# Rescheduling the SSM side work of layer 0 (lag products, masked copies, stores, parameter reload), double-buffering the turned B weights, and reordering layer-1 loads and the start of the output projection

A Trainium2 kernel in raw Bass, reviewed for correctness before it was run.

## The reference

~~~python
import math
import jax, jax.numpy as jnp
from jax import lax
import numpy as np
D_MODEL = 1024
BATCH = 1
SEQ = 256
DEPTH = 2
CTX_LEN = 256
GRID_W = 64
W_FOURIER = D_MODEL // 2
N_FOURIER_GROUPS = 4
W_SSM = D_MODEL // 2
SSM_GROUP = 16
N_SSM_GROUPS = W_SSM // SSM_GROUP
SSM_STATE = 64
DT_MIN = 1e-3
DT_MAX = 1e-1
D_FF = ((8 * D_MODEL // 3 + 255) // 256) * 256
N_EXPERTS = 8
TOP_K = 2
D_FF_EXPERT = 7 * D_MODEL // 2
N_DENSE = (DEPTH + 1) // 2
N_MOE = DEPTH // 2
OFF_SSM = W_FOURIER
OFF_GA = W_FOURIER + W_SSM
OFF_GB = OFF_GA + D_MODEL
IN_COLS = OFF_GB + D_MODEL
EPS = 1e-6
POS_BASE = 10000.0
kernel_name = 'fourier_s5_gated_moe_diffusion_block'
def rmsnorm(x, g):
    xf = x.astype(jnp.float32)
    y = xf * lax.rsqrt(jnp.mean(xf * xf, axis=-1, keepdims=True) + EPS)
    return (y * g.astype(jnp.float32)).astype(x.dtype)
def sincos_2d(rows, dim, dtype):
    t = jnp.arange(rows * GRID_W)
    r = (t // GRID_W).astype(jnp.float32)
    col = (t % GRID_W).astype(jnp.float32)
    quarter = dim // 4
    omega = 1.0 / (POS_BASE ** (jnp.arange(quarter, dtype=jnp.float32) / quarter))
    ar = r[:, None] * omega
    ac = col[:, None] * omega
    return jnp.concatenate([jnp.sin(ar), jnp.cos(ar), jnp.sin(ac), jnp.cos(ac)], axis=-1).astype(dtype)
def adaln(cond, w_mod, b_mod):
    return jnp.split(jax.nn.silu(cond) @ w_mod + b_mod, 6, axis=-1)
def fourier_mix(u):
    b, n, _ = u.shape
    ug = u.reshape(b, n, N_FOURIER_GROUPS, W_FOURIER // N_FOURIER_GROUPS).astype(jnp.float32)
    y = jnp.fft.fft2(ug, axes=(1, 3), norm='ortho').real
    return y.reshape(b, n, W_FOURIER).astype(u.dtype)
def zoh_discretise(a_re, a_im, log_dt, b_re, b_im):
    lam = lax.complex(a_re.astype(jnp.float32), a_im.astype(jnp.float32))
    dt = jnp.exp(log_dt.astype(jnp.float32))[:, None]
    lam_dt = lam * dt
    lam_bar = jnp.exp(lam_dt)
    b_mat = lax.complex(b_re.astype(jnp.float32), b_im.astype(jnp.float32))
    b_bar = ((lam_bar - 1.0) / lam)[..., None] * b_mat
    return lam_dt, lam_bar, b_bar
def _scan_op(e1, e2):
    a1, b1 = e1
    a2, b2 = e2
    return a1 * a2, a2 * b1 + b2
def diag_scan(bu, lam_bar, lam_dt, h0):
    n = bu.shape[1]
    a = jnp.broadcast_to(lam_bar, bu.shape)
    _, h = lax.associative_scan(_scan_op, (a, bu), axis=1)
    if h0 is not None:
        steps = jnp.arange(1, n + 1, dtype=jnp.float32)[:, None, None]
        h = h + jnp.exp(lam_dt[None] * steps)[None] * h0[:, None]
    return h
def s5_branch(u_ctx, u_lat, a_re, a_im, log_dt, b_re, b_im, c_re, c_im, d_skip, need_ctx):
    dtype = u_lat.dtype
    def groups(u):
        return u.reshape(u.shape[0], u.shape[1], N_SSM_GROUPS, SSM_GROUP).astype(jnp.float32)
    uc = groups(u_ctx)
    ul = groups(u_lat)
    d = d_skip.astype(jnp.float32).reshape(N_SSM_GROUPS, SSM_GROUP)
    y_lat = d * ul
    y_ctx = d * uc
    for direction in range(2):
        rev = direction == 1
        flip = (lambda t: jnp.flip(t, axis=1)) if rev else (lambda t: t)
        lam_dt, lam_bar, b_bar = zoh_discretise(a_re[direction], a_im[direction], log_dt[direction],
                                                b_re[direction], b_im[direction])
        c_mat = lax.complex(c_re[direction].astype(jnp.float32), c_im[direction].astype(jnp.float32))
        bu_c = jnp.einsum('blgh,gph->blgp', flip(uc).astype(jnp.complex64), b_bar)
        h_c = diag_scan(bu_c, lam_bar, lam_dt, None)
        bu_l = jnp.einsum('blgh,gph->blgp', flip(ul).astype(jnp.complex64), b_bar)
        h_l = diag_scan(bu_l, lam_bar, lam_dt, h_c[:, -1])
        y_lat = y_lat + flip(jnp.einsum('blgp,ghp->blgh', h_l, c_mat).real)
        if need_ctx:
            y_ctx = y_ctx + flip(jnp.einsum('blgp,ghp->blgh', h_c, c_mat).real)
    def finish(y):
        return jax.nn.gelu(y).reshape(y.shape[0], y.shape[1], W_SSM).astype(dtype)
    return (finish(y_ctx) if need_ctx else None), finish(y_lat)
def merge_branches(p, y_s, w_four, w_glu_a, w_glu_b, w_out):
    g_a = jax.nn.sigmoid(p[..., OFF_GA:OFF_GB])
    g_b = jax.nn.sigmoid(p[..., OFF_GB:])
    y_a = fourier_mix(p[..., :OFF_SSM]) @ w_four
    y_b = (y_s @ w_glu_a) * jax.nn.sigmoid(y_s @ w_glu_b)
    return (g_a * y_a + g_b * y_b) @ w_out
def token_mixer(a_ctx, a_lat, w_in, w_four, a_re, a_im, log_dt, b_re, b_im, c_re, c_im,
                d_skip, w_glu_a, w_glu_b, w_out, need_ctx):
    p_lat = a_lat @ w_in
    if need_ctx:
        p_ctx = a_ctx @ w_in
        s_ctx = p_ctx[..., OFF_SSM:OFF_GA]
    else:
        p_ctx = None
        s_ctx = a_ctx @ w_in[:, OFF_SSM:OFF_GA]
    y_ctx, y_lat = s5_branch(s_ctx, p_lat[..., OFF_SSM:OFF_GA], a_re, a_im, log_dt,
                             b_re, b_im, c_re, c_im, d_skip, need_ctx)
    out_lat = merge_branches(p_lat, y_lat, w_four, w_glu_a, w_glu_b, w_out)
    out_ctx = merge_branches(p_ctx, y_ctx, w_four, w_glu_a, w_glu_b, w_out) if need_ctx else None
    return out_ctx, out_lat
def swiglu(t, w_gate, w_up, w_down):
    return (jax.nn.silu(t @ w_gate) * (t @ w_up)) @ w_down
def moe_swiglu(t, w_router, b_router, w_gate, w_up, w_down):
    b, n, d = t.shape
    tok = t.reshape(b * n, d)
    logits = (tok @ w_router).astype(jnp.float32) + b_router.astype(jnp.float32)
    top_v, top_i = lax.top_k(logits, TOP_K)
    top_w = jax.nn.softmax(top_v, axis=-1)
    combine = jnp.sum(jax.nn.one_hot(top_i, N_EXPERTS, dtype=jnp.float32) * top_w[..., None], axis=1)
    combine = combine.astype(tok.dtype)
    out = jnp.zeros_like(tok)
    for e in range(N_EXPERTS):
        out = out + combine[:, e:e + 1] * swiglu(tok, w_gate[e], w_up[e], w_down[e])
    return out.reshape(b, n, d)
def channel_mixer(l, t, ffn_w_gate, ffn_w_up, ffn_w_down,
                  moe_w_router, moe_b_router, moe_w_gate, moe_w_up, moe_w_down):
    i = l // 2
    if l % 2 == 0:
        return swiglu(t, ffn_w_gate[i], ffn_w_up[i], ffn_w_down[i])
    return moe_swiglu(t, moe_w_router[i], moe_b_router[i], moe_w_gate[i], moe_w_up[i], moe_w_down[i])
def setup_inputs(seed: int = 0) -> dict:
    key = jax.random.key(seed)
    ks = jax.random.split(key, 32)
    f32 = jnp.float32
    def nrm(k, shape, scale):
        return scale * jax.random.normal(k, shape, f32)
    G, P, H = N_SSM_GROUPS, SSM_STATE, SSM_GROUP
    a_im_init = math.pi * jnp.arange(P, dtype=f32)
    return {
        'x': nrm(ks[0], (BATCH, SEQ, D_MODEL), 1.0),
        'c': nrm(ks[1], (BATCH, D_MODEL), 1.0),
        'ctx': nrm(ks[2], (BATCH, CTX_LEN, D_MODEL), 1.0),
        'c_ctx': nrm(ks[3], (D_MODEL,), 1.0),
        'w_mod': nrm(ks[4], (DEPTH, D_MODEL, 6 * D_MODEL), 0.5 * D_MODEL ** -0.5),
        'b_mod': nrm(ks[5], (DEPTH, 6 * D_MODEL), 0.02),
        'norm1_g': 1.0 + nrm(ks[6], (DEPTH, D_MODEL), 0.02),
        'norm2_g': 1.0 + nrm(ks[7], (DEPTH, D_MODEL), 0.02),
        'w_in': nrm(ks[8], (DEPTH, D_MODEL, IN_COLS), D_MODEL ** -0.5),
        'w_four': nrm(ks[9], (DEPTH, W_FOURIER, D_MODEL), W_FOURIER ** -0.5),
        'ssm_a_re': -0.5 + nrm(ks[10], (DEPTH, 2, G, P), 0.01),
        'ssm_a_im': a_im_init + nrm(ks[11], (DEPTH, 2, G, P), 0.01),
        'ssm_log_dt': jax.random.uniform(ks[12], (DEPTH, 2, G), f32, math.log(DT_MIN), math.log(DT_MAX)),
        'ssm_b_re': nrm(ks[13], (DEPTH, 2, G, P, H), (2 * H) ** -0.5),
        'ssm_b_im': nrm(ks[14], (DEPTH, 2, G, P, H), (2 * H) ** -0.5),
        'ssm_c_re': nrm(ks[15], (DEPTH, 2, G, H, P), (2 * P) ** -0.5),
        'ssm_c_im': nrm(ks[16], (DEPTH, 2, G, H, P), (2 * P) ** -0.5),
        'ssm_d': nrm(ks[17], (DEPTH, W_SSM), 1.0),
        'w_glu_a': nrm(ks[18], (DEPTH, W_SSM, D_MODEL), W_SSM ** -0.5),
        'w_glu_b': nrm(ks[19], (DEPTH, W_SSM, D_MODEL), W_SSM ** -0.5),
        'w_out': nrm(ks[20], (DEPTH, D_MODEL, D_MODEL), D_MODEL ** -0.5),
        'ffn_w_gate': nrm(ks[21], (N_DENSE, D_MODEL, D_FF), D_MODEL ** -0.5),
        'ffn_w_up': nrm(ks[22], (N_DENSE, D_MODEL, D_FF), D_MODEL ** -0.5),
        'ffn_w_down': nrm(ks[23], (N_DENSE, D_FF, D_MODEL), D_FF ** -0.5),
        'moe_w_router': nrm(ks[24], (N_MOE, D_MODEL, N_EXPERTS), D_MODEL ** -0.5),
        'moe_b_router': nrm(ks[25], (N_MOE, N_EXPERTS), 0.01),
        'moe_w_gate': nrm(ks[26], (N_MOE, N_EXPERTS, D_MODEL, D_FF_EXPERT), D_MODEL ** -0.5),
        'moe_w_up': nrm(ks[27], (N_MOE, N_EXPERTS, D_MODEL, D_FF_EXPERT), D_MODEL ** -0.5),
        'moe_w_down': nrm(ks[28], (N_MOE, N_EXPERTS, D_FF_EXPERT, D_MODEL), D_FF_EXPERT ** -0.5),
        'final_g': 1.0 + nrm(ks[29], (D_MODEL,), 0.02),
    }
def reference(x, c, ctx, c_ctx, w_mod, b_mod, norm1_g, norm2_g, w_in, w_four,
              ssm_a_re, ssm_a_im, ssm_log_dt, ssm_b_re, ssm_b_im, ssm_c_re, ssm_c_im, ssm_d,
              w_glu_a, w_glu_b, w_out, ffn_w_gate, ffn_w_up, ffn_w_down,
              moe_w_router, moe_b_router, moe_w_gate, moe_w_up, moe_w_down, final_g):
    rows = x.shape[1] // GRID_W
    h = x + sincos_2d(rows, D_MODEL, x.dtype)[None]
    z = ctx
    for l in range(DEPTH):
        need_ctx = l < DEPTH - 1
        sh1, sc1, g1, sh2, sc2, g2 = [m[:, None, :] for m in adaln(c, w_mod[l], b_mod[l])]
        csh1, csc1, cg1, csh2, csc2, cg2 = adaln(c_ctx, w_mod[l], b_mod[l])
        a_lat = rmsnorm(h, norm1_g[l]) * (1.0 + sc1) + sh1
        a_ctx = rmsnorm(z, norm1_g[l]) * (1.0 + csc1) + csh1
        o_ctx, o_lat = token_mixer(a_ctx, a_lat, w_in[l], w_four[l],
                                   ssm_a_re[l], ssm_a_im[l], ssm_log_dt[l],
                                   ssm_b_re[l], ssm_b_im[l], ssm_c_re[l], ssm_c_im[l], ssm_d[l],
                                   w_glu_a[l], w_glu_b[l], w_out[l], need_ctx)
        h = h + g1 * o_lat
        f_lat = rmsnorm(h, norm2_g[l]) * (1.0 + sc2) + sh2
        h = h + g2 * channel_mixer(l, f_lat, ffn_w_gate, ffn_w_up, ffn_w_down,
                                   moe_w_router, moe_b_router, moe_w_gate, moe_w_up, moe_w_down)
        if need_ctx:
            z = z + cg1 * o_ctx
            f_ctx = rmsnorm(z, norm2_g[l]) * (1.0 + csc2) + csh2
            z = z + cg2 * channel_mixer(l, f_ctx, ffn_w_gate, ffn_w_up, ffn_w_down,
                                        moe_w_router, moe_b_router, moe_w_gate, moe_w_up, moe_w_down)
    return rmsnorm(h, final_g)
_drawn_inputs = setup_inputs
def setup_inputs(seed=0):
    import zlib
    import numpy as np
    out = dict(_drawn_inputs(seed))
    spreads = {}
    factors = {'ctx': 64.0,
     'c_ctx': 64.0,
     'norm1_g': 8.0,
     'norm2_g': 3.573,
     'ssm_a_re': 64.0,
     'ssm_a_im': 43.576,
     'ssm_log_dt': 46.744,
     'ssm_b_re': 46.864,
     'ssm_b_im': 42.56,
     'ssm_c_re': 59.64,
     'ssm_c_im': 46.112,
     'moe_b_router': 4.614,
     'final_g': 8.531}
    for name, (base, spread) in spreads.items():
        noise = np.random.default_rng([zlib.crc32(name.encode()), seed]).standard_normal(out[name].shape)
        drawn = base * np.exp(spread * noise) if base else spread * noise
        out[name] = __import__('jax').numpy.asarray(drawn.astype(out[name].dtype))
    for name, factor in factors.items():
        out[name] = (out[name] * factor).astype(out[name].dtype)
    return out
~~~

## The kernel before

This version passed the check below.

Parts that the change does not touch are left out, as marked.

~~~python
from contextlib import ExitStack
import numpy as np
import concourse.bass as bass
from concourse import mybir
F32 = mybir.dt.float32
F32R = mybir.dt.float32r
I32 = mybir.dt.int32
U32 = mybir.dt.uint32
ALU = mybir.AluOpType
ACT = mybir.ActivationFunctionType
AX = mybir.AxisListType
P = 128
D = 1024
KD = D // P
CTX = 256
SEQ = 256
NT = CTX + SEQ
DEPTH = 2
WF = 512
MB = WF // P
CHUNK = 8
NCH = NT // CHUNK
ST = 64
SG = 16
FF = 2816
FB = FF // P
PARTS = (12, 10)
NE = 8
FE = 3584
FCH = FE // 512
EPS = 1e-6
RING = 3
MRING = 3
SLOT = 4096
PLACES = KD // 2 * (SEQ // 64 + 64)
NLAG = 2 * CHUNK - 1
GW = NLAG * SG
ADA_TILES = 12 * DEPTH
MOD_BATCH = (4, 8, 12, ADA_TILES)
FFN_MOD = 12
ITS = 2 * MB
HALF_C = NCH // 2
C_ID, C_ONE, C_SEL, C_E16, C_MC = 0, 128, 256, 264, 280
C_FIRST = 282
C_TRI, C_IOTA, C_CS, C_CN, C_SN = 282, 410, 666, 922, 1434
C_N = 1946
# ... lines 47 to 76 left out
def program(nc, a, out, bps, cks, gds, uds, yds):
    top = ExitStack()
    with top:
        def sem(name):
            return top.enter_context(nc.semaphore(name))
        def sb(stack, name, shape, dt=F32):
            return stack.enter_context(nc.sbuf_tensor(name, shape, dt))
        ps = top.enter_context(nc.psum_tensor("ps", [P, 8, 512], F32))
# ... lines 85 to 108 left out
        params_in = sem("params_in")
        landed = [sem(f"landed{i}") for i in range(RING)]
        dve_step = sem("dve_step")
        act_step = sem("act_step")
        silu_c_ready = sem("silu_c_ready")
        mod_bank_zero = sem("mod_bank_zero")
        mod_rows_done = sem("mod_rows_done")
        mod_rows_taken = sem("mod_rows_taken")
        mod_cols_done = sem("mod_cols_done")
        mod_cols_taken = sem("mod_cols_taken")
        bbar_ready = sem("bbar_ready")
        powers_made = sem("powers_made")
        bw_stored = sem("bw_stored")
        c_made = sem("c_made")
        b_masked = sem("b_masked")
        cw_stored = [sem(f"cw_stored{i}") for i in range(2)]
        lags_done = sem("lags_done")
        g_made = sem("g_made")
        g_stored = sem("g_stored")
        u_stored = sem("u_stored")
        pack_in = sem("pack_in")
        toep_in = sem("toep_in")
        y_stored = [sem(f"y_stored{i}") for i in range(2)]
        ys_in = sem("ys_in")
        sq_ready = sem("sq_ready")
# ... lines 134 to 145 left out
        scan_step = sem("scan_step")
        mix_ready = sem("mix_ready")
        out_ready = sem("out_ready")
        out_stored = sem("out_stored")
# ... lines 150 to 215 left out
            ffn_tiles += [("ffn_down" + str(part), 0, n) for n in range(4)]
        def mods(*ts):
            return [("mod", 0, t) for t in ts]
        stream = mods(0, 1, 2, 3) + [("w_in", 0, 1)] + mods(4) + [("w_in", 0, 2)] + mods(5) + [("w_in", 0, 3), ("pack", 0, 0)]
        stream += mods(6) + [("w_in", 0, 0)] + mods(7) + [("w_in", 0, 4)] + mods(8) + [("w_in", 0, 5)] + mods(9)
        stream += [("ck", 0, 0), ("toep", 0, 0), ("ck", 0, 1), ("w_four", 0, 0)] + mods(10)
        stream += [("ys", 0, 0), ("ys", 0, 1), ("w_glu_b", 0, 0)] + mods(11) + [("w_glu_a", 0, 0)]
        stream += [("w_out", 0, 0), ("w_out", 0, 1)]
        for i, key in enumerate(ffn_tiles):
            stream += [key] + (mods(FFN_MOD + i - 1) if 0 < i <= ADA_TILES - FFN_MOD else [])
        stream += [("w_in", 1, 1), ("w_in", 1, 0), ("bp", 1, 0), ("pack", 1, 0), ("bp", 1, 1)]
        stream += [("w_in", 1, n) for n in (2, 3, 4, 5)]
        stream += [("toep", 1, 0), ("ck", 1, 0), ("ck", 1, 1), ("w_four", 1, 0), ("ys", 1, 0), ("ys", 1, 1)]
        stream += [("w_glu_b", 1, 0), ("w_glu_a", 1, 0), ("w_out", 1, 0), ("w_out", 1, 1)]
        moves = stream
        stream = [k for k in stream if k[0] not in ("pack", "toep", "ys")]
        stream_at = {k: i for i, k in enumerate(stream)}
        last_use = {}
        for l in range(DEPTH):
            last_use.update({("w_in", l, 1): ("u", l, 3), ("w_in", l, 0): ("f", l, 3),
                             ("w_in", l, 2): ("ga", l, 3), ("w_in", l, 3): ("ga", l, 7),
                             ("w_in", l, 4): ("gb", l, 3), ("w_in", l, 5): ("gb", l, 7),
                             ("w_four", l, 0): ("ya", l, 7), ("w_glu_b", l, 0): ("glub", l, 7),
                             ("w_glu_a", l, 0): ("glua", l, 7), ("w_out", l, 0): ("out", l, 3),
                             ("w_out", l, 1): ("out", l, 7)})
            last_use.update({("bp", l, h): ("E", l, 2 * h + 1, 1) for h in range(2)})
            last_use.update({("ck", l, mh): ("Y", l, mh, 1) for mh in range(2)})
            for n in range(FB // 2):
                last_use[("ffn_gu", l, n)] = ("up", l, 2 * n + 1)
# ... lines 245 to 252 left out
        def tile_src(key):
            n, l, i = key
            if n == "mod":
                return a["w_mod"][i]
            if n in ("w_in", "w_out"):
                return a[n][l, i]
            if n in ("w_four", "w_glu_a", "w_glu_b"):
                return a[n][l]
            if n[:3] == "ffn":
                return a[n][i]
            if n == "bp":
                return bps[i]
            return cks[l * 2 + i]
        lows = ExitStack()
        aTl = sb(lows, "aTl", [P, KD, NT], F32R)
        ringl = [sb(lows, f"ringl{i}", [P, SLOT], F32R) for i in range(RING)]
        lows.close()
        early = ExitStack()
        aT = sb(early, "aT", [P, KD, NT])
        ring = [sb(early, f"ring{i}", [P, SLOT]) for i in range(RING)]
        silu_c = sb(early, "silu_c", [P, KD, 2])
        silu4 = sb(early, "silu4", [P, KD, 4, 8])
        mid = ExitStack()
        mix = ExitStack()
        zt = sb(mix, "zt", [P, CHUNK, 2, 32])
        lam1 = sb(mix, "lam1", [P, 2, 2 * 32])
        wv = sb(mix, "wv", [P, 2, 2 * 32])
        raw = sb(mix, "raw", [P, 2, 2, 32, SG])
        tmp = sb(mix, "tmp", [P, 32 * SG])
        work1 = ExitStack()
        CW1 = sb(work1, "CW1", [P, 2, 4, (CHUNK + 1) * SG])
        LB1 = sb(work1, "LB1", [P, 4, 2, 32])
        Gs1 = sb(work1, "Gs1", [P, 2, GW])
        work1.close()
        BP0 = sb(mix, "BP0", [P, 2, 4, P])
        BWs = sb(mix, "BWs", [P, 4, 2, P])
        G = sb(mix, "G", [P, KD, NT])
        pack = sb(mix, "pack", [P, MB, NT])
        GR = sb(mix, "GR", [P, 2 * SLOT])
        G2 = GR[:, 0:SLOT].rearrange("p (k t) -> p k t", k=KD)
        R3 = GR[:, SLOT:2 * SLOT]
        Q = R3.rearrange("p (a m c) -> p a m c", a=4, m=4)
        par = ExitStack()
        zi = sb(par, "zi", [P, 2, 2 * 32])
        ldt = sb(par, "ldt", [P, 2 * 32])
        zs = sb(par, "zs", [P, 14, 2 * 32])
        zint = sb(par, "zint", [P, 2 * 32], I32)
        par.close()
        uF = sb(mix, "uF", [P, MB, NT])
        prep = ExitStack()
        BP1 = sb(prep, "BP1", [P, 2, 4, P])
        prep.close()
        H = sb(mix, "H", [P, NCH + 1, 2, 32])
        work = ExitStack()
        CW0 = sb(work, "CW0", [P, 2, 4, (CHUNK + 1) * SG])
        LB0 = sb(work, "LB0", [P, 4, 2, 32])
        Gs0 = sb(work, "Gs0", [P, 2, GW])
        work.close()
        stage = sb(mix, "stage", [P, MB, NT])
        sc1 = sb(mix, "sc1", [P, 2, 32])
        sc2 = sb(mix, "sc2", [P, 2, 32])
        mix.close()
        BPs, CWs, LBs, Gss = [BP0, BP1], [CW0, CW1], [LB0, LB1], [Gs0, Gs1]
        pack4 = pack[:].rearrange("p m (g c) -> p m g c", g=8)
        sg = sb(mid, "sg", [P, 2, NT])
        ffn_whole = ExitStack()
        hid = sb(ffn_whole, "hid", [P, max(PARTS), NT])
        ffn_whole.close()
        ffn = ExitStack()
        hidl = sb(ffn, "hidl", [P, max(PARTS), NT], F32R)
        hidh = sb(ffn, "hidh", [P, max(PARTS), NT], F32R)
        FWH = [sb(ffn, f"FWH{i}", [P, SLOT], F32R) for i in range(2)]
        aTh = sb(ffn, "aTh", [P, KD, NT], F32R)
        ffn.close()
        mid.close()
        early.close()
        moe = ExitStack()
        XGh = sb(moe, "XGh", [P, KD, 2 * P], F32R)
        XGl = sb(moe, "XGl", [P, KD, 2 * P], F32R)
        hTh = sb(moe, "hTh", [P, 2, 4, P], F32R)
        hTl = sb(moe, "hTl", [P, 2, 4, P], F32R)
        mring = [sb(moe, f"mring{i}", [P, SLOT]) for i in range(MRING)]
        WH = [sb(moe, f"WH{i}", [P, SLOT], F32R) for i in range(2)]
        WL = [sb(moe, f"WL{i}", [P, SLOT], F32R) for i in range(2)]
# ... lines 337 to 349 left out
        S = sb(moe, "S", [P, 2, 2 * P], F32R)
# ... lines 351 to 395 left out
        MISC = len(misc_order)
        FIRST = 5
        FTOK_BANK = (0, 1, 2, 4)
        TILES = len(moe_order)
        HALF = SLOT // 2
# ... lines 401 to 430 left out
        def _(sp):
            sp.dma_start(silu_c[:], a["cT"]).then_inc(cond_in, 16)
            sp.dma_start(con[:, 0:C_FIRST], a["con"][:, 0:C_FIRST]).then_inc(con_in, 16)
            def ring_load(key):
                n = stream_at[key]
                if n == 1:
                    for t, name in ((bmod, "bmod"), (gains, "gains")):
                        sp.dma_start(t[:], a[name]).then_inc(vectors_in, 16)
                if n == RING + 2:
                    sp.dma_start(raw[:].rearrange("p a r c h -> p (a r c h)"), a["bc"][0]).then_inc(raw_in, 16)
                    sp.dma_start(con[:, C_FIRST:C_N], a["con"][:, C_FIRST:C_N]).then_inc(inputs_in, 16)
                    for t, name in ((dskip, "dskip"), (wrt, "wrt"), (brt, "brt")):
                        sp.dma_start(t[:], a[name]).then_inc(inputs_in, 16)
                if key[0] == "bp":
                    sp.wait_ge(bw_stored, 16 * 4 * (key[2] + 1))
                if key[0] == "ck":
                    for b in range(2):
                        sp.wait_ge(cw_stored[b], 16 * (4 * key[1] + 2 * (key[2] + 1)))
                if n >= RING:
                    before = stream[n - RING]
                    if before[0] == "mod":
                        sp.wait_ge(mod_rows_done, before[2] + 1)
                    else:
                        _, done, _, at, _ = place(last_use[before])
                        sp.wait_ge(done, at + 1)
                src = tile_src(key)
                sp.dma_start(ring[n % RING][:, 0:src.shape[-1]], src).then_inc(landed[n % RING], 16)
# ... lines 458 to 529 left out
        def _(act):
# ... lines 531 to 552 left out
                    act.wait_ge(mod_cols_done, t // 4)
                nc.scalar.activation(mrow[:], ps[:, 2, :], ACT.Copy).then_inc(mod_rows_taken, 1)
            def masked(l, n):
                b = n % 2
                c0 = 8 * (n // 2) + 4 * (n % 2)
                act.wait_ge(bbar_ready, l + 1)
                if l == 0 and n == 0:
                    act.wait_ge(u_stored, 16 * 4)
                if l == 1 and n == 0:
                    for mh in range(2):
                        act.wait_ge(y_stored[mh], 16 * CHUNK)
                if l == 1 and n == 1:
                    act.wait_ge(bw_stored, 16 * ITS)
                if n >= 2:
                    act.wait_ge(lags_done, ITS * l + n - 1)
                for c in range(2):
                    nc.scalar.activation(LBs[b][:].rearrange("p g r (c h) -> p c r g h", c=2)[:, c],
                                         raw[:, 0, :, c0:c0 + 4, :], ACT.Copy,
                                         scale=con[:, C_MC + c:C_MC + c + 1]).then_inc(b_masked, 1)
            def turned(l, n):
                mh, q = n // 4, n % 4
                if l == 1 and n:
                    act.wait_ge(bw_stored, 16 * n)
                for r in range(2):
                    bank, free = arrived(act, ("turn", l, n, r))
                    dst = GR[:, SLOT * mh + D * q:SLOT * mh + D * q + D] if l == 0 else BWs[:].rearrange("p g r c -> p (g r c)")
                    nc.scalar.activation(dst.rearrange("p (g r c) -> p r g c", g=4, r=2)[:, r],
                                         bank.rearrange("p (g c) -> p g c", g=4), ACT.Copy).then_inc(free, 1)
                if l == 1:
                    for r in range(2):
                        taken(act, ("turn", l, n, r))
                    act.dma_start(bps[mh][:, D * q:D * q + D], BWs[:].rearrange("p g r c -> p (g r c)"))\
                        .then_inc(bw_stored, 16)
            def store_reads(l, n):
                b = n % 2
                o = 0 if n % 2 == 0 else SG
                act.wait_ge(c_made, ITS * l + n + 1)
                act.dma_start(cks[2 * l + n // 4][:, D * (n % 4):D * (n % 4) + D].rearrange("p (a c) -> p a c", a=8),
                              CWs[b][:].rearrange("p r g c -> p (r g) c")[:, :, o:o + P]).then_inc(cw_stored[b], 16)
            def store_lags(l, mh):
                act.wait_ge(g_made, 2 * l + mh + 1)
                act.dma_start(gds[l, 2 * mh:2 * mh + 2].rearrange("m p c -> p m c"), Gss[mh][:]).then_inc(g_stored, 16)
            def stage_u(l, m):
                key = ("u", l, m)
                bank, free = arrived(act, key)
                if l == 1 and m == 0:
                    act.wait_ge(cw_stored[0], 16 * ITS)
                    act.wait_ge(g_stored, 16 * 4)
                nc.scalar.activation(stage[:, m, :].rearrange("p (j c) -> p j c", j=CHUNK),
# ... lines 602 to 604 left out
            def stage_y(l, mh):
                n = NCH - HALF_C * l
                for c in range(2):
# ... lines 608 to 611 left out
                    if mh == 0 and c == 0 and l == 1:
                        act.wait_ge(u_stored, 16 * 8)
                    dst = stage[:].rearrange("p m t -> p (m t)")[:, 16 * n * mh:16 * n * mh + 16 * n]
                    nc.scalar.activation(dst.rearrange("p (g c n) -> p c g n", c=2, n=n)[:, c],
                                         bank.rearrange("p (g n) -> p g n", n=NCH)[:, :, HALF_C * l:NCH],
                                         ACT.Gelu_apprx_tanh).then_inc(free, 1)
            mod_rows(0)
            mod_rows(1)
            def root(k, l, n):
                bank, free = arrived(act, (k, l, n))
                rows = slice(ST if (l, n) == (1, 1) else 0, P)
                nc.scalar.activation(rms[rows, 0:P], bank[rows, 0:P], ACT.Sqrt, scale=1.0 / D,
                                     bias=epst[rows, 0:1]).then_inc(free, 1)
            def evac(key, dst, func=ACT.Copy, cols=NT):
                bank, free = arrived(act, key)
                nc.scalar.activation(dst, bank[:, 0:cols], func).then_inc(free, 1)
            def weights_high(i):
                if i >= len(ffn_tiles):
# ... lines 630 to 650 left out
            for l in range(DEPTH):
                t0 = CTX * l
                n = NT - t0
                root("ss", l, 0)
                if l == 0:
# ... lines 656 to 662 left out
                if l == 0:
                    for k in range(4):
                        evac(("ga", l, k), G[:, k, t0:NT], ACT.Sigmoid, n)
                        turned(0, 2 * k)
                        turned(0, 2 * k + 1)
                        if k == 1:
                            mod_rows(5)
                    masked(0, 0)
                    masked(0, 1)
                    for k in range(4, 8):
                        evac(("ga", l, k), G[:, k, t0:NT], ACT.Sigmoid, n)
                        if k == 5:
                            mod_rows(6)
                for m in range(4):
                    evac(("f", l, m), uF[:, m, t0:NT], cols=n)
                    if l == 0 and m == 1:
                        mod_rows(7)
                for m in range(4):
                    for t in range(2 * l, 4):
                        evac(("dft1", l, m, t), Q[:, t, m, :], cols=2 * P)
                for m in range(4):
                    for s in range(l, 2):
                        evac(("dft2", l, m, s), uF[:, m, s * 256:s * 256 + 256], cols=256)
                if l == 1:
                    for m in range(8):
                        evac(("ga", l, m), G[:, m, t0:NT], ACT.Sigmoid, n)
                if l == 0:
                    mod_rows(8)
                for m in range(8):
                    if l == 0 and m == 3:
                        store_lags(0, 0)
                    evac(("gb", l, m), G2[:, m, t0:NT], ACT.Sigmoid, n)
                    if l == 0 and m < 4:
                        for i in range(2 * m, 2 * m + 2):
                            store_reads(0, i)
                        for i in range(2 * m + 2, 2 * m + 4):
                            if i < ITS:
                                masked(0, i)
                    if l == 0 and m == 4:
                        store_lags(0, 1)
                        act.wait_ge(b_masked, 2 * ITS)
                        act.dma_start(raw[:].rearrange("p a r c h -> p (a r c h)"), a["bc"][1]).then_inc(raw_in, 16)
                    if l == 0 and m == 5:
                        mod_rows(9)
                stage_y(l, 0)
                stage_y(l, 1)
                if l == 0:
                    for m in range(8):
                        turned(1, m)
                    mod_rows(10)
                for m in range(8):
                    if l == 0 and m >= 4:
                        masked(1, m - 4)
                        store_reads(1, m - 4)
                    evac(("glub", l, m), aT[:, m, t0:NT], ACT.Sigmoid, n)
                if l == 0:
                    mod_rows(11)
                    act.wait_ge(mix_ready, 8)
                    weights_high(0)
                    for k in range(4, 8):
                        masked(1, k)
                        store_reads(1, k)
                    for mh in range(2):
                        store_lags(1, mh)
                    weights_high(1)
                root("ss", l, 1)
                shift(l, 1)
                if l == 0:
                    ahead = 2
                    for part, size in enumerate(PARTS):
                        m0 = part * PARTS[0]
                        for m in range(m0, m0 + size):
                            if m - m0 >= 2:
                                taken(act, ("up", l, m - 2))
                            evac(("gate", l, m), sg[:, m % 2, :], ACT.Silu)
                            if m > m0:
                                hidden_high(m - 1, m0)
# ... lines 740 to 757 left out
            def split(t, buf, x, halves=(0, 1)):
# ... lines 759 to 761 left out
                for h in halves:
                    o = slice(HALF * h, HALF * h + HALF)
                    nc.scalar.activation(WH[buf][:, o], mring[t % MRING][:, o], ACT.Copy).then_inc(high_done, 1)
            def take_high(pas, i, what, dst, par=0):
                b, _, u = misc_use(pas, i, what, par)
                act.wait_ge(misc_done, u + 1)
                nc.scalar.activation(dst, ps[:, 6 + b, :], ACT.Copy).then_inc(misc_high, 1)
            def take_weights(pas, i, par, to):
                b, _, u = misc_use(pas, i, ("W", 0), par)
# ... lines 771 to 828 left out
        def _(dve):
            V = nc.vector
# ... lines 831 to 841 left out
            BIG = 12582912.0
            def exp_to(dst, x, n, r, w, ti, cols):
                c = slice(0, cols)
                link(V.tensor_scalar(n[:, c], x, -87.0, 88.0, ALU.max, ALU.min))
# ... lines 846 to 935 left out
            def tables(l):
# ... lines 937 to 957 left out
                dve.wait_ge(bbar_ready, l + 1)
            def spread(l, n, which, dst, ks):
                c0 = 8 * (n // 2) + 4 * (n % 2)
                cnt_ = len(ks)
# ... lines 962 to 967 left out
                x1, x2 = (v[:, 0:4 * cnt_ * SG].rearrange("p (g k h) -> p g k h", g=4, h=SG) for v in (tmp, rms))
                V.tensor_tensor(dst[0], lam_r, v_r, ALU.mult)
                V.tensor_tensor(dst[1], lam_r, v_i, ALU.mult)
                V.tensor_tensor(x1, lam_i, v_i, ALU.mult)
                link(V.tensor_tensor(x2, lam_i, v_r, ALU.mult))
                V.tensor_tensor(dst[0], dst[0], x1, ALU.subtract)
                if which == 0:
                    return V.tensor_tensor(dst[1], dst[1], x2, ALU.add)
                return V.scalar_tensor_tensor(dst[1], x2, -1.0, dst[1], ALU.mult, ALU.subtract)
            def in_powers(l, n):
                d, b, back = n % 2, (n % 2 if l == 0 else 0), 2 - l
# ... lines 979 to 989 left out
                spread(l, n, 0, [v[:, r, :, js, :] for r in range(2)], ks).then_inc(powers_made, 1)
                dve.wait_ge(powers_made, ITS * l + n + 1)
            def out_powers(l, n):
                d, b = n % 2, n % 2
                c0 = 8 * (n // 2) + 4 * d
                if n == 0:
                    if l == 0:
                        dve.wait_ge(u_stored, 16 * 4)
                    else:
                        for mh in range(2):
                            dve.wait_ge(y_stored[mh], 16 * CHUNK)
                if n == 1:
                    for r in range(2):
                        _, done, _, at, _ = place(("turn", l, ITS - 1, r))
                        dve.wait_ge(done, at + 1)
                    if l == 1:
                        dve.wait_ge(bw_stored, 16 * ITS)
                if n >= 2:
                    dve.wait_ge(lags_done, ITS * l + n - 1)
                    dve.wait_ge(cw_stored[b], 16 * (4 * l + n // 2))
                v = CWs[b][:].rearrange("p r g (k h) -> p r g k h", h=SG)
                q0 = 0 if d else CHUNK
                V.tensor_copy(v[:, 0, :, q0, :], raw[:, 1, 0, c0:c0 + 4, :])
                V.tensor_scalar(v[:, 1, :, q0, :], raw[:, 1, 1, c0:c0 + 4, :], -1.0, None, ALU.mult)
                qs = slice(1, CHUNK + 1) if d else slice(0, CHUNK)
                ks = list(range(1, CHUNK + 1)) if d else list(range(CHUNK, 0, -1))
                spread(l, n, 1, [v[:, r, :, qs, :] for r in range(2)], ks).then_inc(c_made, 1)
                dve.wait_ge(c_made, ITS * l + n + 1)
            def lag_rows(l, mh):
                key = ("lag", l, mh)
# ... lines 1020 to 1093 left out
            for l in range(DEPTH):
# ... lines 1095 to 1119 left out
                UN = 8
# ... lines 1121 to 1143 left out
                for m in range(8):
# ... lines 1145 to 1147 left out
                    bank, free = arrived(dve, ("ya", l, m))
                    V.tensor_tensor(G[:, m, t0:NT], G[:, m, t0:NT], bank[:, 0:n_], ALU.mult).then_inc(free, 1)
                if l == 0:
                    for k in range(4):
                        out_powers(1, k)
                for m in range(8):
                    taken(dve, ("glub", l, m))
                    taken(dve, ("gb", l, m))
                    bank, free = arrived(dve, ("glua", l, m))
                    V.tensor_tensor(aT[:, m, t0:NT], aT[:, m, t0:NT], bank[:, 0:n_], ALU.mult).then_inc(free, 1)
                    taken(dve, ("glua", l, m))
                    g2 = G2[:, m, t0:NT].rearrange("p (c j) -> p c j", j=CHUNK)
                    link(V.tensor_tensor(g2, g2, aT[:, m, t0:NT].rearrange("p (j c) -> p c j", j=CHUNK)[:, :, ::-1], ALU.mult))
                    V.tensor_tensor(G[:, m, t0:NT], G[:, m, t0:NT], G2[:, m, t0:NT], ALU.add).then_inc(mix_ready, 1)
                if l == 0:
                    lag_rows(1, 0)
# ... lines 1164 to 1175 left out
                if l == 0:
                    for b in range(2):
                        dve.wait_ge(cw_stored[b], 16 * ITS)
                    dve.wait_ge(g_stored, 16 * 4)
                    ahead = 2
# ... lines 1181 to 1342 left out
        def _(pe):
            mm = nc.tensor.matmul
            def mod_sums(t):
# ... lines 1346 to 1354 left out
                last.then_inc(mod_rows_done, 1)
            def mod_turn(t):
                if t % 4 < 3:
                    return
# ... lines 1359 to 1366 left out
            def turn(l, n):
                b = n % 2 if l == 0 else 0
                pe.wait_ge(powers_made, ITS * l + n + 1)
                for r in range(2):
                    bank = bank_for(pe, ("turn", l, n, r))
                    for g in range(4):
                        last = nc.tensor.transpose(bank[:, P * g:P * g + P], BPs[b][:, r, g, :], ident)
                    last.then_inc(side_done, 1)
            def lags(l, n):
                b = n % 2
                mh, q = n // 4, n % 4
                pe.wait_ge(c_made, ITS * l + n + 1)
                pe.wait_ge(b_masked, 2 * (ITS * l + n + 1))
                bank = bank_for(pe, ("lag", l, mh)) if q == 0 else place(("lag", l, mh))[0]
                o = GW * (q // 2) + (SG * (CHUNK - 1) if q % 2 else 0)
# ... lines 1382 to 1390 left out
            def slot(key):
                n = stream_at[key]
                pe.wait_ge(landed[n % RING], 16 * (n // RING + 1))
                return ring[n % RING]
            def product(key, pairs, cols=NT, blocks=None):
                bank = bank_for(pe, key)
                for k, (w, x) in enumerate(pairs):
                    if blocks:
                        pe.wait_ge(blocks[0], blocks[1] + k + 1)
                    last = mm(bank[:, 0:cols], w, x, start=(k == 0), stop=(k == len(pairs) - 1))
                last.then_inc(place(key)[1], 1)
            def split_product(key, wh, wl, xh, xl, n, blocks, tile):
                bank = bank_for(pe, key)
                for k in range(n):
# ... lines 1405 to 1407 left out
                for k in range(n):
                    if blocks:
                        pe.wait_ge(blocks[0], blocks[1] + k + 1)
                    mm(bank, wh[:, k, :], xl[:, k, :], start=False, stop=False)
                pe.wait_ge(w_low, tile)
# ... lines 1413 to 1440 left out
            for l in range(DEPTH):
# ... lines 1442 to 1478 left out
                for m in range(4):
                    h = m // 2
                    w = (GR[:, SLOT * h:SLOT * h + SLOT] if l == 0 else slot(("bp", l, h))[:])\
                        .rearrange("p (m d g r c) -> p m d g r c", m=2, d=2, g=4, r=2)[:, m % 2]
                    for d in range(2):
# ... lines 1484 to 1496 left out
                if l == 0:
                    for k in range(4, 8):
                        gate_a(k)
                        if k == 5:
                            mod_sums(6)
                    mod_turn(6)
                    fourier_in()
                    mod_turn(7)
                pe.wait_ge(inputs_in, 4 * 16)
                for m in range(4):
                    taken(pe, ("f", l, m))
                    for t in range(2 * l, 4):
                        product(("dft1", l, m, t), [(uF[:, m, P * t:P * t + P], con[:, C_CS:C_CS + 256])], 256)
                for m in range(4):
                    for s in range(l, 2):
                        pairs = []
                        for k in range(2):
                            t = 2 * s + k
                            taken(pe, ("dft1", l, m, t))
                            pairs += [(Q[:, t, m, 0:P], con[:, C_CN + 256 * k:C_CN + 256 * k + 256]),
                                      (Q[:, t, m, P:2 * P], con[:, C_SN + 256 * k:C_SN + 256 * k + 256])]
                        product(("dft2", l, m, s), pairs, 256)
                if l == 0:
                    mod_sums(8)
                for name, tile in ((("gb", 4),) if l == 0 else (("ga", 2), ("gb", 4))):
                    for h in range(2):
                        w = slot(("w_in", l, tile + h))[:].rearrange("p (k c) -> p k c", k=KD)
                        for m in range(4):
                            product((name, l, 4 * h + m),
                                    [(w[:, k, P * m:P * m + P], aT[:, k, t0:NT]) for k in range(KD)], n_)
                            if l == 0 and h == 0:
                                if m == 0:
                                    mod_turn(8)
                                lags(0, 2 * m)
                                lags(0, 2 * m + 1)
                            if l == 0 and (h, m) == (1, 1):
                                mod_sums(9)
                        if l == 0 and h == 1:
                            mod_turn(9)
                n = NCH - HALF_C * l
                for mh in range(2):
                    w = slot(("ck", l, mh))[:].rearrange("p (m d r g c) -> p m d r g c", m=2, d=2, r=2, g=4)
                    banks = [bank_for(pe, ("Y", l, mh, c)) for c in range(2)]
                    if mh == 0:
                        pe.wait_ge(scan_step, 4 * NCH * (l + 1))
                    for i in range(8):
                        m, g = 2 * mh + i // 4, i % 4
# ... lines 1544 to 1556 left out
                    for i in range(8):
                        m, g = 2 * mh + i // 4, i % 4
                        for c in range(2):
# ... lines 1560 to 1562 left out
                            if i == 7:
                                last.then_inc(side_done, 1)
                w = slot(("w_four", l, 0))[:].rearrange("p (k c) -> p k c", k=MB)
                for m in range(4):
                    taken(pe, ("dft2", l, m, 1))
                for m in range(8):
                    product(("ya", l, m), [(w[:, k, P * m:P * m + P], uF[:, k, t0:NT]) for k in range(MB)], n_)
                    if l == 0:
                        turn(1, m)
                if l == 0:
                    mod_sums(10)
                for name in ("glub", "glua"):
                    w = slot(("w_" + name[:3] + "_" + name[3], l, 0))[:].rearrange("p (k c) -> p k c", k=MB)
                    pe.wait_ge(ys_in, 16 * 2 * (l + 1))
                    for m in range(8):
                        product((name, l, m), [(w[:, k, P * m:P * m + P], pack[:, k, 0:CHUNK * n]) for k in range(MB)], n_)
                        if l == 0 and name == "glub" and m >= 4:
                            lags(1, m - 4)
                        if l == 0 and name == "glub" and m == 0:
                            mod_turn(10)
                    if l == 0 and name == "glub":
                        mod_sums(11)
                if l == 0:
                    mod_turn(11)
                pe.wait_ge(mix_ready, 8 * l + 8)
                for h in range(2):
                    w = slot(("w_out", l, h))[:].rearrange("p (k c) -> p k c", k=KD)
                    for m in range(4):
                        product(("out", l, 4 * h + m),
                                [(w[:, k, P * m:P * m + P], G[:, k, t0:NT]) for k in range(KD)], n_)
                        if l == 0 and 1 <= 4 * h + m <= 4:
                            lags(1, 3 + 4 * h + m)
                sums(l, 1)
                inverse_rows(l, 1)
                if l == 0:
                    for i_, (name, _, t) in enumerate(ffn_tiles):
                        pe.wait_ge(w_high, i_ + 1)
                        part = int(name[-1]) if name[-1] in "01" else None
                        w_ = tile_src(ffn_tiles[i_]).shape[-1]
                        low = ringl[stream_at[ffn_tiles[i_]] % RING][:, 0:w_]
                        if part is None:
                            wh, wl = (v.rearrange("p (u k c) -> p u k c", u=2, k=KD) for v in (FWH[i_ % 2][:], low))
# ... lines 1605 to 1618 left out
                        if 1 < i_ <= ADA_TILES - FFN_MOD + 1:
                            mod_turn(FFN_MOD + i_ - 2)
                        if 0 < i_ <= ADA_TILES - FFN_MOD:
                            mod_sums(FFN_MOD + i_ - 1)
# ... lines 1623 to 1780 left out
            last.then_inc(last_spread, 1)
def layout(x, c, ctx, c_ctx, w_mod, b_mod, norm1_g, norm2_g, w_in, w_four, ssm_a_re, ssm_a_im, ssm_log_dt,
           ssm_b_re, ssm_b_im, ssm_c_re, ssm_c_im, ssm_d, w_glu_a, w_glu_b, w_out, ffn_w_gate, ffn_w_up,
           ffn_w_down, moe_w_router, moe_b_router, moe_w_gate, moe_w_up, moe_w_down, final_g):
# ... lines 1785 to 1827 left out
def declare(nc, arrays):
    a = {k: nc.dram_tensor("in_" + k, v.shape, F32, kind="ExternalInput").ap() for k, v in arrays.items()}
    out = nc.dram_tensor("out", (P, KD, SEQ), F32, kind="ExternalOutput").ap()
    bps = nc.dram_tensor("bps", (2, P, SLOT), F32, kind="Internal").ap()
    cks = nc.dram_tensor("cks", (2 * DEPTH, P, SLOT), F32, kind="Internal").ap()
    gds = nc.dram_tensor("gds", (DEPTH, MB, P, GW), F32, kind="Internal").ap()
    uds = nc.dram_tensor("uds", (DEPTH, MB, P, NT), F32, kind="Internal").ap()
    yds = nc.dram_tensor("yds", (DEPTH, MB, P, NT), F32, kind="Internal").ap()
# ... lines 1836 to 1846 left out
~~~

## The change

The change spreads the layer-0 lag products over six gate products, with the first two issued before `mod_sums(8)`, and matches the scalar engine's masked copies and stores to that rhythm. The layer-1 parameter block `raw` is fetched sooner. The turned B weights get a second staging buffer, `BW1`, with one store semaphore per buffer, so a store overlaps the next evacuation. In layer 1 `w_glu_b` is fetched ahead of the `ys` loads, and the first output product consumes the blocks of `G` as they become ready.

~~~diff
--- before.py
+++ after.py
@@ -117,9 +117,9 @@
         mod_cols_done = sem("mod_cols_done")
         mod_cols_taken = sem("mod_cols_taken")
         bbar_ready = sem("bbar_ready")
         powers_made = sem("powers_made")
-        bw_stored = sem("bw_stored")
+        bw_stored = [sem(f"bw_stored{i}") for i in range(2)]
         c_made = sem("c_made")
         b_masked = sem("b_masked")
         cw_stored = [sem(f"cw_stored{i}") for i in range(2)]
         lags_done = sem("lags_done")
@@ -224,10 +224,10 @@
         for i, key in enumerate(ffn_tiles):
             stream += [key] + (mods(FFN_MOD + i - 1) if 0 < i <= ADA_TILES - FFN_MOD else [])
         stream += [("w_in", 1, 1), ("w_in", 1, 0), ("bp", 1, 0), ("pack", 1, 0), ("bp", 1, 1)]
         stream += [("w_in", 1, n) for n in (2, 3, 4, 5)]
-        stream += [("toep", 1, 0), ("ck", 1, 0), ("ck", 1, 1), ("w_four", 1, 0), ("ys", 1, 0), ("ys", 1, 1)]
-        stream += [("w_glu_b", 1, 0), ("w_glu_a", 1, 0), ("w_out", 1, 0), ("w_out", 1, 1)]
+        stream += [("toep", 1, 0), ("ck", 1, 0), ("ck", 1, 1), ("w_four", 1, 0), ("w_glu_b", 1, 0), ("ys", 1, 0), ("ys", 1, 1)]
+        stream += [("w_glu_a", 1, 0), ("w_out", 1, 0), ("w_out", 1, 1)]
         moves = stream
         stream = [k for k in stream if k[0] not in ("pack", "toep", "ys")]
         stream_at = {k: i for i, k in enumerate(stream)}
         last_use = {}
@@ -301,8 +301,11 @@
         uF = sb(mix, "uF", [P, MB, NT])
         prep = ExitStack()
         BP1 = sb(prep, "BP1", [P, 2, 4, P])
         prep.close()
+        turns = ExitStack()
+        BW1 = sb(turns, "BW1", [P, 4, 2, P])
+        turns.close()
         H = sb(mix, "H", [P, NCH + 1, 2, 32])
         work = ExitStack()
         CW0 = sb(work, "CW0", [P, 2, 4, (CHUNK + 1) * SG])
         LB0 = sb(work, "LB0", [P, 4, 2, 32])
@@ -441,9 +444,10 @@
                     sp.dma_start(con[:, C_FIRST:C_N], a["con"][:, C_FIRST:C_N]).then_inc(inputs_in, 16)
                     for t, name in ((dskip, "dskip"), (wrt, "wrt"), (brt, "brt")):
                         sp.dma_start(t[:], a[name]).then_inc(inputs_in, 16)
                 if key[0] == "bp":
-                    sp.wait_ge(bw_stored, 16 * 4 * (key[2] + 1))
+                    for b in range(2):
+                        sp.wait_ge(bw_stored[b], 16 * 2 * (key[2] + 1))
                 if key[0] == "ck":
                     for b in range(2):
                         sp.wait_ge(cw_stored[b], 16 * (4 * key[1] + 2 * (key[2] + 1)))
                 if n >= RING:
@@ -561,29 +565,31 @@
                 if l == 1 and n == 0:
                     for mh in range(2):
                         act.wait_ge(y_stored[mh], 16 * CHUNK)
                 if l == 1 and n == 1:
-                    act.wait_ge(bw_stored, 16 * ITS)
+                    for bw in bw_stored:
+                        act.wait_ge(bw, 16 * ITS // 2)
                 if n >= 2:
                     act.wait_ge(lags_done, ITS * l + n - 1)
                 for c in range(2):
                     nc.scalar.activation(LBs[b][:].rearrange("p g r (c h) -> p c r g h", c=2)[:, c],
                                          raw[:, 0, :, c0:c0 + 4, :], ACT.Copy,
                                          scale=con[:, C_MC + c:C_MC + c + 1]).then_inc(b_masked, 1)
             def turned(l, n):
                 mh, q = n // 4, n % 4
-                if l == 1 and n:
-                    act.wait_ge(bw_stored, 16 * n)
+                BW = (BWs, BW1)[n % 2]
+                if l == 1 and n >= 2:
+                    act.wait_ge(bw_stored[n % 2], 16 * (n // 2))
                 for r in range(2):
                     bank, free = arrived(act, ("turn", l, n, r))
-                    dst = GR[:, SLOT * mh + D * q:SLOT * mh + D * q + D] if l == 0 else BWs[:].rearrange("p g r c -> p (g r c)")
+                    dst = GR[:, SLOT * mh + D * q:SLOT * mh + D * q + D] if l == 0 else BW[:].rearrange("p g r c -> p (g r c)")
                     nc.scalar.activation(dst.rearrange("p (g r c) -> p r g c", g=4, r=2)[:, r],
                                          bank.rearrange("p (g c) -> p g c", g=4), ACT.Copy).then_inc(free, 1)
                 if l == 1:
                     for r in range(2):
                         taken(act, ("turn", l, n, r))
-                    act.dma_start(bps[mh][:, D * q:D * q + D], BWs[:].rearrange("p g r c -> p (g r c)"))\
-                        .then_inc(bw_stored, 16)
+                    act.dma_start(bps[mh][:, D * q:D * q + D], BW[:].rearrange("p g r c -> p (g r c)"))\
+                        .then_inc(bw_stored[n % 2], 16)
             def store_reads(l, n):
                 b = n % 2
                 o = 0 if n % 2 == 0 else SG
                 act.wait_ge(c_made, ITS * l + n + 1)
@@ -686,23 +692,24 @@
                 if l == 1:
                     for m in range(8):
                         evac(("ga", l, m), G[:, m, t0:NT], ACT.Sigmoid, n)
                 if l == 0:
+                    for i in range(2):
+                        store_reads(0, i)
+                        masked(0, i + 2)
                     mod_rows(8)
                 for m in range(8):
+                    evac(("gb", l, m), G2[:, m, t0:NT], ACT.Sigmoid, n)
+                    if l == 0 and m + 2 < ITS:
+                        store_reads(0, m + 2)
+                    if l == 0 and m + 4 < ITS:
+                        masked(0, m + 4)
                     if l == 0 and m == 3:
                         store_lags(0, 0)
-                    evac(("gb", l, m), G2[:, m, t0:NT], ACT.Sigmoid, n)
-                    if l == 0 and m < 4:
-                        for i in range(2 * m, 2 * m + 2):
-                            store_reads(0, i)
-                        for i in range(2 * m + 2, 2 * m + 4):
-                            if i < ITS:
-                                masked(0, i)
-                    if l == 0 and m == 4:
-                        store_lags(0, 1)
                         act.wait_ge(b_masked, 2 * ITS)
                         act.dma_start(raw[:].rearrange("p a r c h -> p (a r c h)"), a["bc"][1]).then_inc(raw_in, 16)
+                    if l == 0 and m == 6:
+                        store_lags(0, 1)
                     if l == 0 and m == 5:
                         mod_rows(9)
                 stage_y(l, 0)
                 stage_y(l, 1)
@@ -1002,9 +1009,10 @@
                     for r in range(2):
                         _, done, _, at, _ = place(("turn", l, ITS - 1, r))
                         dve.wait_ge(done, at + 1)
                     if l == 1:
-                        dve.wait_ge(bw_stored, 16 * ITS)
+                        for bw in bw_stored:
+                            dve.wait_ge(bw, 16 * ITS // 2)
                 if n >= 2:
                     dve.wait_ge(lags_done, ITS * l + n - 1)
                     dve.wait_ge(cw_stored[b], 16 * (4 * l + n // 2))
                 v = CWs[b][:].rearrange("p r g (k h) -> p r g k h", h=SG)
@@ -1516,20 +1524,21 @@
                             pairs += [(Q[:, t, m, 0:P], con[:, C_CN + 256 * k:C_CN + 256 * k + 256]),
                                       (Q[:, t, m, P:2 * P], con[:, C_SN + 256 * k:C_SN + 256 * k + 256])]
                         product(("dft2", l, m, s), pairs, 256)
                 if l == 0:
+                    lags(0, 0)
+                    lags(0, 1)
                     mod_sums(8)
                 for name, tile in ((("gb", 4),) if l == 0 else (("ga", 2), ("gb", 4))):
                     for h in range(2):
                         w = slot(("w_in", l, tile + h))[:].rearrange("p (k c) -> p k c", k=KD)
                         for m in range(4):
                             product((name, l, 4 * h + m),
                                     [(w[:, k, P * m:P * m + P], aT[:, k, t0:NT]) for k in range(KD)], n_)
-                            if l == 0 and h == 0:
-                                if m == 0:
-                                    mod_turn(8)
-                                lags(0, 2 * m)
-                                lags(0, 2 * m + 1)
+                            if l == 0 and (h, m) == (0, 0):
+                                mod_turn(8)
+                            if l == 0 and 4 * h + m < ITS - 2:
+                                lags(0, 4 * h + m + 2)
                             if l == 0 and (h, m) == (1, 1):
                                 mod_sums(9)
                         if l == 0 and h == 1:
                             mod_turn(9)
@@ -1583,14 +1592,14 @@
                     if l == 0 and name == "glub":
                         mod_sums(11)
                 if l == 0:
                     mod_turn(11)
-                pe.wait_ge(mix_ready, 8 * l + 8)
                 for h in range(2):
                     w = slot(("w_out", l, h))[:].rearrange("p (k c) -> p k c", k=KD)
                     for m in range(4):
                         product(("out", l, 4 * h + m),
-                                [(w[:, k, P * m:P * m + P], G[:, k, t0:NT]) for k in range(KD)], n_)
+                                [(w[:, k, P * m:P * m + P], G[:, k, t0:NT]) for k in range(KD)], n_,
+                                blocks=(mix_ready, 8 * l) if h + m == 0 else None)
                         if l == 0 and 1 <= 4 * h + m <= 4:
                             lags(1, 3 + 4 * h + m)
                 sums(l, 1)
                 inverse_rows(l, 1)
~~~

## The check

The check is the build for the chip, then a run in the instruction-level simulator with its race detector on. The run must end, and the outputs must be finite and agree with the reference within bounds. The ways it can end:

A. it passes
B. a data race: two accesses to the same memory (SBUF, PSUM or DRAM) that nothing orders, a PSUM bank conflict among them
C. a semaphore race: a wait that different increments can meet, or an increment or clear that is not ordered with a wait and can change what the wait sees
D. deadlock or hang: instructions wait on each other for ever, whether the build finds the cycle, the simulator stops, or the run times out
E. NaN or inf turns up in an output or on the way
F. wrong values: finite, but they differ from the reference by more than the check allows
G. a read of memory that was never written or still holds another tile's data, or an access out of bounds
H. the build refuses the kernel: no space, an operand or instruction that the hardware rules do not allow, or a check of the builder such as low-precision accumulation
I. the chip stops the program with an error

## The review, before the run

**Reload of `raw` (least trusted).** ACT issues `act.dma_start(raw[:]..., a["bc"][1])`, which overwrites the whole tensor.

- Layer-0 readers on ACT are the `masked(0, i)` copies of `raw[:, 0, ...]`. `act.wait_ge(b_masked, 2 * ITS)` closes these.
- The last layer-0 readers on DVE are the `out_powers(0, n)` calls, n = 0..7. They read `raw[:, 1, 0, c0:c0 + 4, :]` and `raw[:, 1, 1, c0:c0 + 4, :]`.

Before the change the DMA stood at m == 4. It followed `store_reads(0, 7)`, which waits `c_made` >= 8, and `store_lags(0, 1)`, which waits `g_made` >= 2. Both cover all eight `out_powers`.

Now it stands at m == 3. Up to there ACT has run `store_reads` only to index 5, so it has seen `c_made` >= 6. `masked(0, 7)` gives `lags_done` >= 6, which also implies only `c_made` >= 6. `store_lags(0, 0)` gives `g_made` >= 1. `store_reads(0, 6)` and `store_reads(0, 7)` come at m = 4 and 5, after the DMA.

So `out_powers(0, 6)` and `out_powers(0, 7)` are ordered before the overwrite only if DVE runs `lag_rows(0, 0)` after them. That part of the DVE stream is not shown.

The evidence is against that order. `lag_rows(0, 0)` needs only lags 0..3, which `out_powers(0, 5)` has already waited for. The old ACT stream asked for `g_made` >= 1 before `store_reads(0, 6)`. Layer 1 calls `lag_rows(1, 0)` after only four visible `out_powers`. With that order, the DMA write and the DVE reads of `raw` have nothing between them.

**Lag chain, deadlock.** On PE, `lags(0, m + 2)` follows gb m. It needs `masked(0, m + 2)`, which ACT runs at step m - 2 or before the loop, and `out_powers(0, m + 2)`. That call needs lags m and `store_reads(0, m)`, both earlier. `masked(0, m + 4)` needs `lags(0, m + 2)`, which PE issues right after gb m. Even one main bank gives no cycle. Lags 0 and 1 precede `mod_sums(8)`, and ACT needs them before `mod_rows(8)`; this is consistent. The six calls for `4 * h + m` in 0..5 give lags 2..7.

**`bw_stored` counts.** Four stores per parity give 64 on each semaphore, and `16 * ITS // 2` is 64. Tile h of `bp` waits 32 * (h + 1) on each. `turned(1, n)` waits 16 * (n // 2) on its own semaphore before reusing the buffer, so each semaphore has one DMA in flight. Safe.

**`BW1` placement.** It takes 1024 floats over the start of `H`. ACT writes it after both `stage_y(0, ...)` calls, so PE has finished its layer-0 reads of `H`, and PE had waited for the whole scan. DVE waits on both semaphores in `out_powers(1, 1)` before layer 1 writes `H`.

The zero column of `H` must already be rewritten for layer 1. By the allocation sizes `aTh` spans floats 21504..25600 of this region and `H` starts at 21760, so the FFN overwrote it in the passing version too. Safe.

**Layer-1 load order.** Filtering out `ys` leaves the ring order unchanged. `w_glu_b` waits for `("Y", 1, 0, 1)`, three tiles back, which does not depend on `ys`. Safe.

**First output product.** `blocks=(mix_ready, 8 * l)` waits 8l + 1 through 8l + 8 for k = 0..7, and each increment sits on the final add into `G[:, m]`. Later products follow in PE order. DVE's `glua` loop needs no later PE work. Safe.

**CW/LB reuse and PSUM.** The `cw_stored` and `lags_done` guards are unchanged. The relative order of the lag groups is kept, and their completions still precede Y. Shapes and numerics do not change.

A 0.18, B 0.66, C 0.02, D 0.05, E 0.01, F 0.05, G 0.01, H 0.01, I 0.01

Forecast: B

## The result

The version failed with a data race.

~~~text
RaceCondition: Single-core race (core 0)
WRITE(raw) without proper synchronization with prior op READ(raw) which is DVE instruction #522, but this WRITE is only synchronized with DVE instructions through #521. The current op is SDMA packets on HWDGE queue of Activation (qActDynamicHW) engines 0,1,2,3,4,5,6,7,8,9,10,11,12,13,14,15 (#15 on engine 0).
Prior Instruction I-3654 : DVE TensorCopy wait:S[cw_stored0]>=48 out=[dt.float32@CW0_set+128:[[1152, 128], [144, 4], [1, 16]]] in=[dt.float32@raw_set+1408:[[2048, 128], [1, 64]]] 
Current Instruction I-1045 : ACT DMACopy wait:S[b_masked]>=16 out=[dt.float32@raw_set:[[2048, 128], [1, 2048]]] in=[dt.float32@in_bc_set+262144:[[2048, 128], [1, 2048]]] queue=qActDynamicHW mode=Copy oob_is_err=True cce_op=AluOpType.bypass single_packet=False ant_dge_precooked=True  update:S[raw_in]+=16
~~~

## The repair

A later version passed the same check. Against the failing version:

~~~diff
--- before.py
+++ after.py
@@ -697,20 +697,21 @@
                         store_reads(0, i)
                         masked(0, i + 2)
                     mod_rows(8)
                 for m in range(8):
                     evac(("gb", l, m), G2[:, m, t0:NT], ACT.Sigmoid, n)
                     if l == 0 and m + 2 < ITS:
                         store_reads(0, m + 2)
                     if l == 0 and m + 4 < ITS:
                         masked(0, m + 4)
-                    if l == 0 and m == 3:
+                    if l == 0 and m == 4:
                         store_lags(0, 0)
+                    if l == 0 and m == 5:
                         act.wait_ge(b_masked, 2 * ITS)
                         act.dma_start(raw[:].rearrange("p a r c h -> p (a r c h)"), a["bc"][1]).then_inc(raw_in, 16)
                     if l == 0 and m == 6:
                         store_lags(0, 1)
                     if l == 0 and m == 5:
                         mod_rows(9)
                 stage_y(l, 0)
                 stage_y(l, 1)
                 if l == 0:
~~~

## Why

**The fault.** At m == 3 the scalar engine issues `act.dma_start(raw[:]..., a["bc"][1])`, which replaces all of `raw` with the layer-1 parameters. The vector engine still has layer-0 reads of `raw` to make, and nothing orders those reads before the write.

**Which read the tool names.** The prior instruction reads `raw_set+1408`.

- `raw` is `[P, 2, 2, 32, SG]`, so the strides of its later dimensions are 1024, 512, 16 and 1. Offset 1408 is 1024 + 24 * 16, which is `raw[:, 1, 0, 24:28, :]`.
- In `out_powers`, `c0 = 8 * (n // 2) + 4 * d` with `d = n % 2`, so c0 = 24 means n = 6.
- Two other fields agree. Its wait `cw_stored0>=48` is 16 * (6 // 2), and `CW0_set+128` is `q0 = CHUNK` times 16.

The read is therefore the first `V.tensor_copy` of `out_powers(0, 6)`.

**What the write had waited for.** Its own wait is `b_masked>=16`, that is 2 * ITS. This count covers only the scalar engine's copies in `masked`. The earlier waits in the scalar engine's stream reach the following values:

- `store_reads(0, 5)` at m == 3 requires `c_made` >= 6.
- `masked(0, 7)` requires `lags_done` >= 6, which again implies `c_made` >= 6.
- `store_lags(0, 0)` requires `g_made` >= 1.

`store_reads(0, 6)` and `store_reads(0, 7)`, which wait for 7 and 8, come at m == 4 and m == 5, after the DMA. The tool says the write is ordered only through #521, while the read is #522. If `lag_rows(0, 0)` makes the first `g_made` increment, as the name and `store_lags` suggest, it must precede `out_powers(0, 6)` in the vector stream.

`out_powers(0, 7)` was exposed too. It waits for `cw_stored[1]` to reach 48, which needs the store issued by `store_reads(0, 5)` in the same trip as the reload. The tool stopped at the first pair, so this second exposure comes from counting.

The older version issued the DMA at m == 4. By then `store_reads(0, 7)` had run at m == 3 and `store_lags(0, 1)` just before the DMA, so all eight `out_powers` were covered.

**The repair.** The added `if l == 0 and m == 5:` before the `b_masked` wait and the DMA is the cure. At m == 5, `store_reads(0, m + 2)` is `store_reads(0, 7)`, and it runs first. It waits for `c_made` >= 8, which the last instruction of `out_powers(0, 7)` raises. All layer-0 reads of `raw` by `out_powers` stand at or before that instruction in the vector engine's order. This is a real order through a semaphore, not a silenced check.

Moving `store_lags(0, 0)` from m == 3 to m == 4 does not order `raw`. It waits for the same `g_made` >= 1 in either place. The `BW1` buffer, the split `bw_stored`, the load order and the `blocks` wait are unchanged in the version that passed.

**Not settled.** The reported run does not show whether wrong bytes were actually read. The place of `lag_rows(0, 0)` in the vector stream is inferred, because those lines are left out.

## On a chip

It could do harm: the engines and the DMA run independently, and the Trainium skill's "Trainium Architecture — The Big Picture" calls unsynchronised access to the same memory a real hazard. If the reload landed first, `out_powers(0, 6)` or `out_powers(0, 7)` would build layer-0 tables from layer-1 C values, giving wrong results; nothing shown says that the chip would report it. This rests on that page and the code; no chip run is shown.

## The review in hindsight

The review forecast B and named the right pair of accesses.

The deciding step was to list the readers of `raw` by engine. It then saw that "`act.wait_ge(b_masked, 2 * ITS)` closes these" only for the scalar engine. After that it counted what the scalar engine had waited for at m == 3: "Up to there ACT has run `store_reads` only to index 5, so it has seen `c_made` >= 6." The tool's read is `out_powers(0, 6)`, the first call beyond that count.

The one open point was where `lag_rows(0, 0)` stands among the `out_powers` calls, in lines left out. The review said so and argued from the older order of waits and from layer 1. Those arguments were suggestive rather than binding, and the report's "only synchronized with DVE instructions through #521" supports them. The visible code did not settle this point before the run.

One useful number was not worked out. `out_powers(0, 7)` waits for `cw_stored[1]` to reach 48, so it cannot start before the store from `store_reads(0, 5)` lands, and that store is issued in the same m == 3 trip as the reload. This makes an overlap easy to picture, but the verdict did not need it.

## What to carry to other kernels

When a reload of a buffer is moved earlier, list every engine that still reads the old contents, and for each one find a wait before the reload that covers its last read. The wait written next to the reload may cover only one of the readers. Here the vector engine's reads had been covered by waits inside neighbouring helper calls. Spreading those calls over more trips, and issuing the DMA one trip earlier, left the last of them (`store_reads(0, 6)`, `store_reads(0, 7)` and `store_lags(0, 1)`) behind the DMA. Recount the semaphore values at the new position.
